# A change to a kernel

A Trainium2 kernel in Tile. Each change is traced through the code before it is run; then its result is given, and at the end why.

## The inputs

From the reference program:

~~~python
D_MODEL = 1024
BATCH = 1
SEQ = 1024
DEPTH = 1
CHUNK = 64
HEAD_DIM = 64
MIX_WIDTH = D_MODEL
A_HEADS = (MIX_WIDTH // 2) // HEAD_DIM
A_KV_HEADS = 2
A_GROUP = A_HEADS // A_KV_HEADS
A_WINDOW = 128
A_BAND_CHUNKS = -(-A_WINDOW // CHUNK) + 1
B_HEADS = (MIX_WIDTH - A_HEADS * HEAD_DIM) // HEAD_DIM
B_LEFT_CHUNKS = 8
B_BAND_CHUNKS = B_LEFT_CHUNKS + 1
B_MAX_REL = 128
D_FF = 4 * D_MODEL
EPS = 1e-6
NEG_INF = -1e30
QA_W = A_HEADS * HEAD_DIM
KA_W = A_KV_HEADS * HEAD_DIM
QB_W = B_HEADS * HEAD_DIM
PROJ_W = QA_W + 2 * KA_W + 3 * QB_W
kernel_name = "hybrid_swa_sink_chunk_relpos_block"
_drawn_inputs = setup_inputs
def setup_inputs(seed: int = 0) -> dict:
    key = jax.random.key(seed)
    ks = jax.random.split(key, 13)
    f32 = jnp.float32
    def nrm(k, shape, scale):
        return jax.random.normal(k, shape, f32) * scale
    return {
        "x": nrm(ks[0], (BATCH, SEQ, D_MODEL), 1.0),
        "norm1_g": 1.0 + nrm(ks[1], (DEPTH, D_MODEL), 0.02),
        "w_in": nrm(ks[2], (DEPTH, D_MODEL, PROJ_W), D_MODEL ** -0.5),
        "sinks_a": nrm(ks[3], (DEPTH, A_HEADS), 0.5),
        "rel_bias_b": nrm(ks[4], (DEPTH, B_HEADS, 2 * B_MAX_REL + 1), 0.1),
        "out_norm_a_g": 1.0 + nrm(ks[5], (DEPTH, QA_W), 0.02),
        "out_norm_b_g": 1.0 + nrm(ks[6], (DEPTH, QB_W), 0.02),
        "w_out": nrm(ks[7], (DEPTH, MIX_WIDTH, D_MODEL), MIX_WIDTH ** -0.5),
        "norm2_g": 1.0 + nrm(ks[8], (DEPTH, D_MODEL), 0.02),
        "w_ff1": nrm(ks[9], (DEPTH, D_MODEL, D_FF), D_MODEL ** -0.5),
        "w_ff2": nrm(ks[10], (DEPTH, D_FF, D_MODEL), D_FF ** -0.5),
        "final_norm_g": 1.0 + nrm(ks[11], (D_MODEL,), 0.02),
    }
def setup_inputs(seed=0):
    import zlib
    import numpy as np
    out = dict(_drawn_inputs(seed))
    spreads = {}
    factors = {'out_norm_a_g': 5.267, 'out_norm_b_g': 5.081, 'norm2_g': 3.961, 'final_norm_g': 2.823}
    for name, (base, spread) in spreads.items():
        noise = np.random.default_rng([zlib.crc32(name.encode()), seed]).standard_normal(out[name].shape)
        drawn = base * np.exp(spread * noise) if base else spread * noise
        out[name] = __import__('jax').numpy.asarray(drawn.astype(out[name].dtype))
    for name, factor in factors.items():
        out[name] = (out[name] * factor).astype(out[name].dtype)
    return out
~~~

## The kernel

This version passes the check below.

~~~python
from contextlib import ExitStack
import concourse.bass as bass
import concourse.tile as tile
from concourse import mybir
from concourse._compat import with_exitstack
from concourse.masks import make_identity
F32 = mybir.dt.float32
F32R = mybir.dt.float32r
AF = mybir.ActivationFunctionType
ALU = mybir.AluOpType
PSUM = bass.MemoryType.PSUM
DRAM = bass.MemoryType.DRAM
P = 128
SEQ = 1024
D = 1024
NK = D // P
TB = SEQ // P
HALF = 512
DFF = 4096
NQ = DFF // (4 * P)
HD = 64
EPS = 1e-6
NEG = -1e30
BIG = 3e38
QA0, KA0, VA0, QB0, KB0, VB0 = 0, 512, 640, 768, 1280, 1792
NPAGES = 35
GQ = 2
AHEAD1 = 2
AT_ONCE = 3
AHEAD2 = 2
LOAD2 = 3
LOOK_AHEAD = 2
START_FILL = 3
A_FILL = 7
B_FILL = (11, 14)
LAST_FILL = ((12, 9), (12, 10))
NEXT_AT = {(4, 2): (1, 2), (6, 4): (1, 1, 2, 2), (10, 4): (1, 3, 4, 7)}
POOL_NORM = ((1, 0), (1, 1))
@with_exitstack
def kernel_body(
    ctx: ExitStack,
    tc: tile.TileContext,
    x: bass.AP,
    xT: bass.AP,
    norm1_g: bass.AP,
    w_in: bass.AP,
    sinks: bass.AP,
    relb: bass.AP,
    dist: bass.AP,
    og: bass.AP,
    w_out: bass.AP,
    norm2_g: bass.AP,
    w_ff1: bass.AP,
    w_ff2: bass.AP,
    final_g: bass.AP,
    out: bass.AP,
):
    nc = tc.nc
    cp = ctx.enter_context(tc.tile_pool(name="cp", bufs=1))
    main = ctx.enter_context(tc.tile_pool(name="main", bufs=1))
    cv = ctx.enter_context(tc.tile_pool(name="cv", bufs=1))
    small = ctx.enter_context(tc.tile_pool(name="small", bufs=4))
    dp = ctx.enter_context(tc.tile_pool(name="dp", bufs=1, space=DRAM))
    def f(ap):
        return ap.bitcast(F32)
    def page(shape, name, dt=F32R):
        return main.tile(shape, dt, tag="pg", bufs=NPAGES, name=name)
    def stage(shape, name, dt=F32):
        return main.tile(shape, dt, tag="ws", bufs=3, name=name)
    ident = cp.tile([P, P], F32, name="ident")
    make_identity(nc, ident)
    ones = cv.tile([P, 1], F32, name="ones")
    nc.vector.memset(ones, 1.0)
    eps4 = cv.tile([P, 1], F32, name="eps4")
    nc.vector.memset(eps4, EPS / 4)
    nsink = cv.tile([P, 8], F32, name="nsink")
    psink = cv.tile([P, 8], F32, name="psink")
    ogc = cv.tile([P, 8], F32, name="ogc")
    g1c = cv.tile([P, 8], F32, name="g1c")
    nc.scalar.dma_start(g1c, norm1_g)
    warm = cv.tile([P, 1], F32, name="warm")
    nc.scalar.activation(warm, eps4, AF.Sqrt)
    small.tile([P, 120], F32, tag="pad", bufs=1, name="pad")
    last_load = [None]
    def load(dst, src, mark=False):
        ins = nc.sync.dma_start(dst, src)
        if last_load[0] is not None:
            dep = mybir.DependencyInfo(mybir.DependencyClass.NoSync, mybir.DependencyReason.DATA)
            tc.add_manual_dep(ins.ins, last_load[0], dep, reason="program order")
        if mark:
            last_load[0] = ins.ins.name
    pe_order = {"on": False, "last": None}
    def pe(ins):
        if pe_order["on"]:
            if pe_order["last"] is not None:
                dep = mybir.DependencyInfo(mybir.DependencyClass.NoSync, mybir.DependencyReason.DATA)
                tc.add_manual_dep(ins.ins, pe_order["last"], dep, reason="program order")
            pe_order["last"] = ins.ins.name
    def matmul(*args, **kw):
        pe(nc.tensor.matmul(*args, **kw))
    def transpose(*args):
        pe(nc.tensor.transpose(*args))
    def split_l(engine, lo, full, hi):
        engine.tensor_tensor(lo, full, f(hi), ALU.subtract)
    def rstd(ss, n, width, name, r=None):
        if r is None:
            r = small.tile([P, width], F32, tag=f"rs{width}", name=f"r_{name}")
        u = small.tile([P, width], F32, tag=f"ru{width}", bufs=2, name=f"u_{name}")
        w = small.tile([P, width], F32, tag=f"rw{width}", bufs=2, name=f"w_{name}")
        q = small.tile([P, width], F32, tag=f"rq{width}", bufs=2, name=f"q_{name}")
        nc.scalar.activation(u, ss, AF.Sqrt, bias=eps4, scale=1.0 / (4 * n))
        nc.vector.tensor_scalar(w, ss, 1.0 / (4 * n), EPS / 4, ALU.mult, ALU.add)
        nc.vector.reciprocal(q, u)
        if width == 1:
            nc.vector.tensor_scalar(w, w, q, u, ALU.mult, ALU.add)
        else:
            nc.vector.tensor_tensor(w, w, q, ALU.mult)
            nc.vector.tensor_tensor(w, w, u, ALU.add)
        nc.vector.reciprocal(r, w)
        return r
    def mm3(ps, a, b, start, stop, shared=False):
        matmul(ps, a[0], b[0], start=start, stop=False, skip_group_check=shared)
        matmul(ps, a[0], b[1], start=False, stop=False, skip_group_check=shared)
        matmul(ps, a[1], b[0], start=False, stop=stop, skip_group_check=shared)
    def load_weight(src, shape, name, low_engine, cuts=1, pieces=1):
        st = stage(shape, f"st_{name}")
        w = [page(shape, f"w{hl}_{name}") for hl in range(2)]
        def steps():
            n = shape[1] // cuts
            for i in range(0, shape[1], n):
                load(st[:, i : i + n], src[:, i : i + n])
                for j in range(i, i + n, n // pieces):
                    c = slice(j, j + n // pieces)
                    nc.scalar.activation(w[0][:, c], st[:, c], AF.Copy)
                    split_l(low_engine, w[1][:, c], st[:, c], w[0][:, c])
                yield
        if cuts > 1:
            return w, steps()
        for _ in steps():
            pass
        return w
    def dram(shape, name):
        return dp.tile(shape, F32, tag=name, name=name)
    yd = dram([8, P, 2, 2, HALF], "yd")
    hB = [dram([P, 2, D], f"hB{n}") for n in range(TB // 2)]
    ud = [[dram([P, 2, HALF], f"ud{n}_{p}") for p in range(1, 8)] for n in range(NQ)]
    ap_ = ExitStack()
    sp_ = ExitStack()
    sp = sp_.enter_context(tc.tile_pool(name="sp", bufs=1))
    sps = sp_.enter_context(tc.tile_pool(name="sps", bufs=1, space=PSUM))
    r1 = cv.tile([P, TB], F32, name="r1")
    R1 = page([P, SEQ], "R1", F32)
    xT_src = xT.rearrange("(k p) s -> p k s", p=P)
    nT = [[[page([P, 2, HALF], f"nT{t}{hl}{g}") for g in range(4)] for hl in range(2)] for t in range(2)]
    xs = {}
    def load_xT(t, k):
        if k % 2 == 0:
            xs[t] = sp.tile([P, 2, HALF], F32, tag="xs", bufs=6, name=f"xs{t}{k // 2}")
        src = xs[t][:, k % 2]
        nc.sync.dma_start(src, xT_src[:, k, t * HALF : (t + 1) * HALF])
        gain = g1c[:, k : k + 1]
        hi, lo = (nT[t][hl][k // 2][:, k % 2] for hl in range(2))
        nc.scalar.activation(hi, src, AF.Copy, scale=gain)
        nc.vector.scalar_tensor_tensor(lo, src, gain, f(hi), ALU.mult, ALU.subtract)
    def token_scales(t):
        ss = small.tile([P, 4], F32, tag="ss4", name=f"ss1_{t}")
        for b in range(4):
            tb = 4 * t + b
            xr = sp.tile([P, D], F32, tag="xr", bufs=4, name=f"xr{tb}")
            load(xr, x[tb * P : (tb + 1) * P, :], True)
            nc.scalar.activation(xr, xr, AF.Square, accum_out=ss[:, b : b + 1])
        rstd(ss, D, 4, f"n1_{t}", r1[:, 4 * t : 4 * t + 4])
    def scales_along(t):
        tp = sps.tile([P, HALF], F32, tag="r", bufs=2, name=f"r1_{t}")
        for b in range(4):
            transpose(tp[:, b * P : (b + 1) * P], r1[:, 4 * t + b : 4 * t + b + 1].to_broadcast([P, P]), ident)
        nc.scalar.activation(R1[:, t * HALF : (t + 1) * HALF], tp, AF.Copy)
    def project(acc, w, t, ks=range(NK)):
        for k in ks:
            n = [nT[t][hl][k // 2][:, k % 2, :] for hl in range(2)]
            mm3(acc, (w[0][:, k], w[1][:, k]), n, k == 0, k == NK - 1)
    def place(acc, kind, name, dst, t, low_engine):
        if name == "vA":
            st = page([P, 2, HALF], f"ts_{name}_{t}")
        else:
            st = main.tile([P, 2, HALF], F32R, tag="tst", bufs=2, name=f"ts_{name}_{t}")
        c = slice(t * HALF, (t + 1) * HALF)
        if kind == "v":
            nc.vector.tensor_tensor(f(st[:, 0]), acc, R1[:, c], ALU.mult)
            return lambda *where: turn_v(st, name, dst, t, *where)
        if kind[0] == "q":
            nc.vector.scalar_tensor_tensor(f(st[:, 1]), acc, HD**-0.5, R1[:, c], ALU.mult, ALU.mult)
        else:
            nc.vector.tensor_tensor(f(st[:, 1]), acc, R1[:, c], ALU.mult)
        nc.scalar.activation(st[:, 0], f(st[:, 1]), AF.Copy)
        split_l(low_engine, st[:, 1], f(st[:, 1]), st[:, 0])
        for hl in range(2):
            for s in range(2):
                src = f(st[s * HD : (s + 1) * HD, hl])
                if kind == "q":
                    nc.sync.dma_start(f(dst[s][hl * HD : (hl + 1) * HD, c]), src)
                else:
                    for rep in range(2):
                        nc.sync.dma_start(f(dst[2 * hl + s][rep * HD : (rep + 1) * HD, c]), src)
    def turn_v(st, name, dst, t, psum, tag, bufs):
        tp = psum.tile([P, 4, 2, HD], F32, tag=tag, bufs=bufs, name=f"vt_{name}_{t}")
        for b in range(4):
            transpose(tp[:, b].rearrange("p a c -> p (a c)"), f(st[:, 0, b * P : (b + 1) * P]), ident)
        hi = dst[t][:, :, :, :HD]
        nc.scalar.activation(hi, tp, AF.Copy)
        split_l(nc.vector, dst[t][:, :, :, HD:], tp, hi)
    def proj_weight(c0, name, low_engine, *cuts):
        return load_weight(w_in[:, c0 : c0 + P].rearrange("(k p) c -> p k c", p=P), [P, NK, P], name, low_engine, *cuts)
    def new_q(name):
        return [page([P, SEQ], f"Q{name}{s}") for s in range(2)]
    def new_k(name):
        return [page([P, SEQ], f"K{name}{s}") for s in range(4)]
    def new_v(name):
        return [page([P, 4, 2, 2 * HD], f"V{name}{t}") for t in range(2)]
    def in_proj(c0, kind, name, dst, new):
        w = proj_weight(c0, name, nc.gpsimd)
        yield
        later = None
        for t in range(2):
            acc = aps.tile([P, HALF], F32, tag="w", bufs=3, name=f"ip_{name}_{t}")
            for k in range(NK):
                project(acc, w, t, (k,))
                if k == 2 and later:
                    later(aps, "w", 3)
                if k == NK - 1:
                    if t == 0:
                        dst.extend(new(name))
                    later = place(acc, kind, name, dst, t, nc.gpsimd)
                yield
        if later:
            yield
            yield
            later(aps, "w", 3)
    dve, pool = nc.vector, nc.gpsimd
    KA, VA, Q = new_k("A"), new_v("A"), new_q("A0")
    first = [("k", KA0, "kA", KA), ("q", QA0, "qA0", Q), ("v", VA0, "vA", VA)]
    def load_steps(plan):
        for work in plan:
            if isinstance(work, int):
                load_xT(0, work)
            else:
                next(work)
    pe_order["on"] = True
    wk, k_steps = proj_weight(KA0, "kA", dve, 4)
    wq, q_steps = proj_weight(QA0, "qA0", dve, 4)
    load_steps([0, k_steps, 1, q_steps, 2, k_steps, 3, q_steps, 4, k_steps, 5, q_steps, 6, k_steps, 7, q_steps])
    wts = [wk, wq, proj_weight(VA0, "vA", pool)]
    token_scales(0)
    for k in range(NK):
        load_xT(1, k)
    token_scales(1)
    load(psink, sinks.partition_broadcast(P))
    load(ogc, og)
    def first_acc(n, t):
        return sps.tile([P, HALF], F32, tag=f"ip{n}{t}", bufs=1, name=f"ip_{first[n][2]}_{t}")
    def first_place(n, t, acc):
        kind, _, name, dst = first[n]
        return place(acc, kind, name, dst, t, nc.vector)
    accs = [first_acc(n, 0) for n in range(3)]
    for n, ks in [(n, (k, k + 1)) for k in range(0, NK, 2) for n in range(2)] + [(2, range(NK))]:
        project(accs[n], wts[n], 0, ks)
    accs0, accs = accs, [first_acc(n, 1) for n in range(3)]
    project(accs[0], wts[0], 1, (0, 1))
    scales_along(0)
    turns = [first_place(n, 0, accs0[n]) for n in range(3)]
    project(accs[0], wts[0], 1, range(2, NK))
    project(accs[1], wts[1], 1)
    Qs = [Q, [], [], []]
    ahead_A1 = in_proj(QA0 + P, "q", "qA1", Qs[1], new_q)
    next(ahead_A1)
    project(accs[2], wts[2], 1, (0, 1))
    turns[2](sps, "r", 2)
    project(accs[2], wts[2], 1, (2, 3))
    scales_along(1)
    first_place(0, 1, accs[0])
    first_place(1, 1, accs[1])
    project(accs[2], wts[2], 1, range(4, NK))
    turn_last = first_place(2, 1, accs[2])
    sp_.close()
    aps = ap_.enter_context(tc.tile_pool(name="aps", bufs=1, space=PSUM, reuse_waits="tile"))
    at = ap_.enter_context(tc.tile_pool(name="at", bufs=1, reuse_waits="tile"))
    padF = [at.tile([P, 2, 2 * P], F32R, name=f"padF{i}") for i in range(1)]
    padL = [at.tile([P, 2, 2 * P], F32R, name=f"padL{i}") for i in range(2)]
    for T in padF:
        nc.gpsimd.memset(f(T[:, :, P:]), 0.0)
    for T in padL:
        nc.gpsimd.memset(f(T[:, :, :P]), 0.0)
    pad_count = [0, 0]
    def window(kind, i):
        nb = min(i, 1 if kind == "A" else 4) + 1
        return i - nb + 1, nb * P
    def scores(kind, i, Q, K, S):
        k0, n = window(kind, i)
        if n > 512:
            parts = [(S[:, 0, :320], 0, 320), (S[:, 1, :320], 320, 320)]
        else:
            w = max(n, 2 * P)
            parts = [(S[:, 0, :w], 0, w)]
        for hl in range(2):
            for dst, o, w in parts:
                matmul(
                    dst, Q[:, i * P : (i + 1) * P], K[hl][:, k0 * P + o : k0 * P + o + w],
                    start=hl == 0, stop=hl == 1,
                )
    def exponentials(kind, i, bias, init, S, pr, nm, sm):
        k0, n = window(kind, i)
        w = (2 if kind == "A" else 5) * P
        bs = bias[:, w - n : w]
        if n > 512:
            v = lambda a: a.rearrange("p (a b) -> p a b", a=2)
            nc.vector.tensor_tensor_reduce(v(pr[:, :n]), S[:, :, :320], v(bs), -1.0, init, ALU.add, ALU.min, nm)
        else:
            nc.vector.tensor_tensor_reduce(pr[:, :n], S[:, 0, :n], bs, -1.0, init, ALU.add, ALU.min, nm)
        nc.scalar.activation(pr[:, :n], pr[:, :n], AF.Exp, bias=nm, scale=-1.0, accum_out=sm)
        return k0, n, pr
    def stats(name):
        return [small.tile([P, 4], F32, tag=t, name=f"{t}_{name}") for t in ("nm", "sm", "rc")]
    def split_transposed(tp, T, lo, hi):
        nc.scalar.activation(T[:, 0, lo:hi], tp, AF.Copy)
        split_l(nc.vector, T[:, 1, lo:hi], tp, T[:, 0, lo:hi])
    sq = {}
    class Pair:
        def __init__(self, kind, j, Q, K, V, y=None):
            self.kind, self.j, self.Q, self.K, self.V, self.y = kind, j, Q, K, V, y
            self.m = j if kind == "A" else 4 + j
            self.bias, self.out = [], {}
        def biases(self):
            if self.bias:
                return self.bias
            for s in range(2):
                h = 2 * self.j + s
                b = at.tile([P, 5 * P], F32, tag="bias", bufs=2, name=f"b_{self.kind}{h}")
                if self.kind == "A":
                    far = b[:, 2 * P : 4 * P]
                    nc.sync.dma_start(far, dist)
                    nc.gpsimd.tensor_scalar(b[:, : 2 * P], far, 2.0 ** -(h + 1), None, ALU.mult)
                else:
                    nc.sync.dma_start(b, relb[h])
                    nc.gpsimd.memset(b[:HD, 5 * P - HD :], NEG)
                    nc.gpsimd.memset(b[HD:, :HD], NEG)
                self.bias.append(b)
            return self.bias
        def rows(self, t):
            if t not in self.out:
                self.out[t] = (
                    at.tile([P, HALF], F32, tag="Y", bufs=2, name=f"Y{self.m}_{t}"),
                    at.tile([P, HALF], F32, tag="yc", bufs=1, name=f"yc{self.m}_{t}"),
                )
            return self.out[t]
        def finish(self, t):
            Y, yc = self.out[t]
            c = slice(t * HALF, (t + 1) * HALF)
            if self.j == 0 and t == 0:
                sq[self.kind] = page([P, SEQ], f"sq{self.kind}", F32)
            acc = sq[self.kind][:, c]
            if self.j == 0:
                nc.gpsimd.tensor_tensor(acc, Y, Y, ALU.mult)
            elif self.m == 7 and t == 1:
                nc.scalar.activation(yc, Y, AF.Square)
                nc.vector.tensor_tensor(acc, acc, yc, ALU.add)
            else:
                y2 = page([P, HALF], f"y2{t}_{self.m}", F32)
                nc.gpsimd.tensor_tensor(y2, Y, Y, ALU.mult)
                nc.gpsimd.tensor_tensor(acc, acc, y2, ALU.add)
            if self.y is None:
                y = page([P, 2, HALF], f"y{t}_{self.m}")
                split_y(y, Y, self.m)
                nc.sync.dma_start(yd[self.m, :, t], f(y))
            else:
                split_y(self.y[t], Y, self.m)
    class UnitA:
        def __init__(self, pair, i0):
            self.pair, self.i0, self.name = pair, i0, f"A{pair.j}_{i0}"
            self.first = [lambda s=s: self.score(s) for s in range(2)]
            self.second = [lambda: self.turn(0), lambda: self.turn(1), lambda: self.apply(0), lambda: self.apply(1)]
            self.P = {}
            self.T = {}
            self.banks = [[x for x in ((i0 - 1, (0,)), (i0 + 1, (1,))) if x[0] >= 0], [(i0, (0, 1))]]
        def score(self, s):
            p, j = self.pair, self.pair.j
            if s == 0:
                self.nm, self.sm, self.rc = stats(self.name)
                self.S = aps.tile([P, 2, 2, 2 * P], F32, tag="S", bufs=2, name=f"S_{self.name}")
            pt = at.tile([P, 5 * P], F32, tag="P", bufs=6, name=f"P_{self.name}_{s}")
            h = 2 * j + s
            for b in range(2):
                scores("A", self.i0 + b, p.Q[s], p.K[j // 2 :: 2], self.S[:, s, b : b + 1])
            for b in range(2):
                c = slice(2 * s + b, 2 * s + b + 1)
                self.P[b, s] = exponentials(
                    "A", self.i0 + b, p.biases()[s], nsink[:, h : h + 1],
                    self.S[:, s, b : b + 1], pt[:, b * 2 * P : (b + 1) * 2 * P], self.nm[:, c], self.sm[:, c],
                )
            if s == 0:
                return
            es = self.S[:, 0, 0, :4]
            for s in range(2):
                c = slice(2 * s, 2 * s + 2)
                nc.scalar.activation(es[:, c], self.nm[:, c], AF.Exp, bias=psink[:, 2 * j + s : 2 * j + s + 1])
            nc.vector.tensor_tensor(self.sm, self.sm, es, ALU.add)
            nc.vector.reciprocal(self.rc, self.sm)
            for (b, s), (k0, n, q) in self.P.items():
                engine = nc.gpsimd if (b, s) in POOL_NORM else nc.vector
                engine.tensor_scalar(q[:, :n], q[:, :n], self.rc[:, 2 * s + b : 2 * s + b + 1], None, ALU.mult)
        def turn(self, u):
            tp = aps.tile([P, HALF], F32, tag="w", bufs=3, name=f"pt_{self.name}_{u}")
            T = self.T[u] = at.tile([P, 2, HALF], F32R, tag="PT", bufs=3, name=f"T_{self.name}_{u}")
            col = 0
            for kb, qs in self.banks[u]:
                for b in qs:
                    for s in range(2):
                        k0, _, q = self.P[b, s]
                        transpose(tp[:, col : col + P], q[:, (kb - k0) * P : (kb - k0 + 1) * P], ident)
                        col += P
            split_transposed(tp[:, :col], T, 0, col)
        def apply(self, u):
            p = self.pair
            if u == 0:
                self.av = aps.tile([P, 2, 2, P], F32, tag="av", bufs=1, name=f"av_{self.name}")
            av = self.av.rearrange("p a b c -> p (a b c)")
            col = 0
            for n, (kb, qs) in enumerate(self.banks[u]):
                w = 2 * P * len(qs)
                for hl in range(2):
                    matmul(
                        av[:, qs[0] * 2 * P : qs[0] * 2 * P + w], p.V[kb // 4][:, kb % 4, p.j // 2],
                        self.T[u][:, hl, col : col + w],
                        start=u == 0 and n == 0 and hl == 0, stop=u == 1 and hl == 1, skip_group_check=True,
                    )
                col += w
            if u == 0:
                return
            ym, yc = p.rows(self.i0 // 4)
            c = slice(self.i0 % 4 * P, (self.i0 % 4 + 2) * P)
            v = lambda a: a.rearrange("p (a b) -> p a b", a=2)
            for s in range(2):
                row = slice(s * HD, (s + 1) * HD)
                nc.scalar.activation(v(yc[row, c]), self.av[HD:, :, s, :], AF.Copy)
                nc.vector.tensor_tensor(v(ym[row, c]), self.av[:HD, :, s, :], v(yc[row, c]), ALU.add)
            if self.i0 % 4 == 2:
                p.finish(self.i0 // 4)
    class UnitB:
        def __init__(self, pair, s, t):
            self.pair, self.s, self.t, self.h = pair, s, t, 2 * pair.j + s
            self.i0, self.name = 4 * t, f"B{self.h}_{t}"
            self.kbs = list(range(max(0, self.i0 - 4), self.i0 + 4))
            self.first = [lambda b=b: self.score(b) for b in range(4)]
            self.second = [lambda n=n: self.step(n) for n in range(len(self.kbs) + 2)]
            self.P = {}
            self.T = {}
        def score(self, b):
            p, h = self.pair, self.h
            if b == 0:
                self.nm, self.sm, self.rc = stats(self.name)
            c = slice(b, b + 1)
            S = aps.tile([P, 2, 512], F32, tag="S", bufs=2, name=f"S_{self.name}_{b}")
            pt = at.tile([P, 5 * P], F32, tag="P", bufs=6, name=f"P_{self.name}_{b}")
            scores("B", self.i0 + b, p.Q[self.s], p.K[self.s :: 2], S)
            k0, n, q = self.P[self.i0 + b] = exponentials(
                "B", self.i0 + b, p.biases()[self.s], BIG, S, pt, self.nm[:, c], self.sm[:, c],
            )
            nc.vector.reciprocal(self.rc[:, c], self.sm[:, c])
            nc.vector.tensor_scalar(q[:, :n], q[:, :n], self.rc[:, c], None, ALU.mult)
        def step(self, n):
            if n < len(self.kbs):
                self.turn(self.kbs[n])
            if n > 1:
                self.apply(self.kbs[n - 2])
        def span(self, kb):
            return range(max(kb, self.i0), min(kb + 4, self.i0 + 3) + 1)
        def turn(self, kb):
            qs = self.span(kb)
            w = len(qs) * P
            tp = aps.tile([P, HALF], F32, tag="w", bufs=3, name=f"pt_{self.name}_{kb}")
            for n, i in enumerate(qs):
                k0, _, q = self.P[i]
                transpose(tp[:, n * P : (n + 1) * P], q[:, (kb - k0) * P : (kb - k0 + 1) * P], ident)
            c0 = (qs[0] - self.i0) * P
            if w == P:
                front = c0 == 0
                pads = padF if front else padL
                T = pads[pad_count[front] % len(pads)]
                pad_count[front] += 1
                lo = 0 if front else P
                c0 -= lo
                split_transposed(tp[:, :w], T, lo, lo + P)
                w = 2 * P
            else:
                T = at.tile([P, 2, HALF], F32R, tag="PT", bufs=3, name=f"T_{self.name}_{kb}")
                split_transposed(tp[:, :w], T, 0, w)
            self.T[kb] = (T, c0, w)
        def apply(self, kb):
            p = self.pair
            first, last = kb == self.kbs[0], kb == self.kbs[-1]
            if first:
                self.av = aps.tile([P, HALF], F32, tag="av", bufs=1, name=f"av_{self.name}")
            T, c0, w = self.T[kb]
            for hl in range(2):
                matmul(
                    self.av[:, c0 : c0 + w], p.V[kb // 4][:, kb % 4, self.s], T[:, hl, :w],
                    start=first and hl == 0, stop=last and hl == 1, skip_group_check=True,
                )
            if not last:
                return
            ym, yc = p.rows(self.t)
            row = slice(self.s * HD, (self.s + 1) * HD)
            nc.scalar.activation(ym[row], self.av[:HD], AF.Copy)
            nc.scalar.activation(yc[row], self.av[HD:], AF.Copy)
            if self.s:
                engine = nc.vector if p.m == 7 and self.t == 1 else nc.gpsimd
                engine.tensor_tensor(ym, ym, yc, ALU.add)
                p.finish(self.t)
    def split_y(y, src, m):
        gain = ogc[:, m : m + 1]
        nc.scalar.activation(y[:, 0], src, AF.Copy, scale=gain)
        nc.vector.scalar_tensor_tensor(y[:, 1], src, gain, f(y[:, 0]), ALU.mult, ALU.subtract)
    def new_y(m):
        return [page([P, 2, HALF], f"y{t}_{m}") for t in range(2)]
    def group_rstd(kind, psum, tag, bufs, r):
        ps = psum.tile([P, TB], F32, tag=tag, bufs=bufs, name=f"ss_{kind}")
        for tb in range(TB):
            matmul(ps[:, tb : tb + 1], sq[kind][:, tb * P : (tb + 1) * P], ones, start=True, stop=True)
        return rstd(ps, HALF, TB, f"g{kind}", r)
    nc.vector.tensor_scalar(nsink, psink, -1.0, None, ALU.mult)
    def load_y(m):
        y = new_y(m)
        for t in range(2):
            nc.sync.dma_start(f(y[t]), yd[m, :, t])
        return y
    def out_weight(m):
        return load_weight(w_out[m * P : (m + 1) * P, :], [P, D], f"o{m}", pool, 1, 2)
    hres = {}
    def out_proj_step(ps, ys, ws, q, tb, c):
        y = ys[q][tb // 4][:, :, tb % 4 * P : (tb % 4 + 1) * P]
        mm3(ps, (y[:, 0], y[:, 1]), [v[:, c] for v in ws[q]], q == 0, q == 3)
    class Filler:
        def __init__(self):
            self.queue = []
            self.due = 0.0
        def add(self, name, work, started=False):
            self.queue.append([name, work, started])
        def ready(self, n):
            for item in self.queue[:n]:
                if not item[2]:
                    next(item[1])
                    item[2] = True
        def step(self):
            while self.queue:
                self.ready(2)
                try:
                    next(self.queue[0][1])
                    return
                except StopIteration:
                    self.queue.pop(0)
        def steps(self, n):
            self.due += n
            while self.due >= 1:
                self.due -= 1
                self.step()
        def finish(self, name):
            while any(q[0] == name for q in self.queue):
                self.step()
    def interleave(unit, nexts, n_fill):
        rows = len(unit.second)
        at_row = NEXT_AT.get((rows, len(nexts)), [n * rows // len(nexts) for n in range(len(nexts))])
        done = 0
        for r, work in enumerate(unit.second):
            work()
            while done < len(nexts) and at_row[done] <= r:
                nexts[done]()
                done += 1
            fill.steps(n_fill / rows)
    def out_proj_a():
        ys, ws = [], []
        for m in range(4):
            ys.append(load_y(m))
            ws.append(out_weight(m))
        yield
        for tb in range(TB):
            h = hres[tb] = page([P, D], f"h{tb}", F32)
            nc.sync.dma_start(h, x[tb * P : (tb + 1) * P, :])
            for dh in range(2):
                c = slice(dh * HALF, (dh + 1) * HALF)
                ps = aps.tile([P, HALF], F32, tag="w", bufs=3, name=f"op_A_{tb}_{dh}")
                for q in range(4):
                    out_proj_step(ps, ys, ws, q, tb, c)
                    if q == 3:
                        nc.vector.scalar_tensor_tensor(h[:, c], ps, rA[:, tb : tb + 1], h[:, c], ALU.mult, ALU.add)
                    yield
    fill = Filler()
    units = []
    fill.add("A1", ahead_A1, True)
    for j in range(4):
        if j > 1:
            fill.add(f"A{j}", in_proj(QA0 + j * P, "q", f"qA{j}", Qs[j], new_q))
        pair = Pair("A", j, Qs[j], KA, VA)
        units += [(UnitA(pair, i0), f"A{j}", A_FILL) for i0 in range(0, TB, 2)]
    y7 = new_y(7)
    for j in range(4):
        Q, K, V = [], [], []
        fill.add(f"B{j}", in_proj(KB0 + j * P, "k", f"kB{j}", K, new_k))
        fill.add(f"B{j}", in_proj(QB0 + j * P, "q", f"qB{j}", Q, new_q))
        fill.add(f"B{j}", in_proj(VB0 + j * P, "v", f"vB{j}", V, new_v))
        pair = Pair("B", j, Q, K, V, y7 if j == 3 else None)
        units += [(UnitB(pair, s, t), f"B{j}", B_FILL[t] if j < 3 else LAST_FILL[t][s]) for t in range(2) for s in range(2)]
    fill.add("out", out_proj_a())
    ahead = []
    def look_ahead(n):
        while len(ahead) < n and todo:
            unit, name, _ = todo.pop(0)
            fill.finish(name)
            ahead.append(unit)
            yield from unit.first
    todo = list(units)
    ys, ws = [], []
    for n, piece in enumerate(look_ahead(LOOK_AHEAD)):
        piece()
        fill.steps(START_FILL)
        if n == 1:
            turn_last(aps, "w", 3)
    for unit, name, n_fill in units:
        if unit.name == "B2_0":
            rA = group_rstd("A", aps, "w", 3, None)
        ahead.remove(unit)
        if unit is units[-1][0]:
            for m in (4, 5, 6):
                ys.append(load_y(m))
                ws.append(out_weight(m))
        interleave(unit, list(look_ahead(LOOK_AHEAD if unit.name[0] == "A" else 1)), n_fill)
    fill.finish("out")
    rB = small.tile([P, TB], F32, tag="rB", bufs=1, name="rB")
    for m in (7,):
        ys.append(load_y(m) if m < 7 else y7)
        ws.append(out_weight(m))
    ap_.close()
    mp_ = ExitStack()
    mp = mp_.enter_context(tc.tile_pool(name="mp", bufs=1, reuse_waits="tile"))
    mps = mp_.enter_context(tc.tile_pool(name="mps", bufs=1, space=PSUM, reuse_waits="tile"))
    def flat(t):
        return t.rearrange("p a b -> p (a b)")
    def page2(shape, name, dt=F32):
        return mp.tile(shape, dt, tag="pg2", bufs=10, name=name)
    def tst(shape, name):
        return main.tile(shape, F32, tag="tst", bufs=2, name=name)
    def pair_psum(name):
        return mps.tile([P, 2, HALF], F32, tag="ab", bufs=3, name=name)
    g2b = mp.tile([P, D], F32, tag="gb", name="g2b")
    nc.sync.dma_start(g2b, norm2_g.partition_broadcast(P))
    opb = {}
    def out_proj_b(tb, qs):
        if 0 in qs:
            opb[tb] = pair_psum(f"op_B_{tb}")
        for q in qs:
            for dh in range(2):
                out_proj_step(opb[tb][:, dh], ys, ws, q, tb, slice(dh * HALF, (dh + 1) * HALF))
            turn()
    rows = {}
    def rows2(tb):
        h = hres.pop(tb)
        ps = flat(opb.pop(tb))
        nc.vector.scalar_tensor_tensor(ps, ps, rB[:, tb : tb + 1], h, ALU.mult, ALU.add)
        ss = small.tile([P, 1], F32, tag="ss", name=f"ss2_{tb}")
        nc.scalar.activation(h, ps, AF.Square, accum_out=ss)
        r = rstd(ss, D, 1, f"n2_{tb}")
        nc.scalar.activation(h, ps, AF.Copy)
        nc.sync.dma_start(hB[tb // 2][:, tb % 2], h)
        if tb % 4 < 2:
            rows[tb] = main.tile([P, 2, HALF], F32, tag="tst", bufs=2, name=f"n2_{tb}")
        else:
            rows[tb] = page([P, 2, HALF], f"n2_{tb}", F32)
        nc.vector.scalar_tensor_tensor(flat(rows[tb]), ps, r, g2b, ALU.mult, ALU.mult)
    X, F, S = {}, {}, {}
    turns = []
    def turn():
        if turns:
            for work in turns.pop(0):
                work()
    def part(n):
        return slice(n * 2 * P, (n + 1) * 2 * P)
    def turned(half, d, n, g):
        tp = mps.tile([P, 2, 2 * P], F32, tag="tp", bufs=2, name=f"tp_{half}{d}_{n}{g}")
        for k in range(2):
            for b in range(2):
                src = rows[4 * half + 2 * n + b][:, d]
                transpose(tp[:, k, b * P : (b + 1) * P], src[:, (2 * g + k) * P : (2 * g + k + 1) * P], ident)
        return tp
    def operand(p, n, g, src, engine):
        if p not in X:
            X[p] = [[page([P, 2, HALF], f"X{p}{hl}{i}") for i in range(2)] for hl in range(2)]
        hi, lo = (X[p][hl][g][:, :, part(n)] for hl in range(2))
        nc.scalar.activation(hi, src, AF.Copy)
        split_l(engine, lo, src, hi)
    def first_half(d, n, g):
        if (d, g) not in F:
            F[d, g] = page2([P, 2, HALF], f"F{d}{g}")
        full = F[d, g][:, :, part(n)]
        nc.scalar.activation(full, turned(0, d, n, g), AF.Copy)
        operand(1 + d, n, g, full, pool)
    def second_half(n, g):
        if g not in S:
            F[2, g] = page([P, 2, HALF], f"F2{g}", F32)
            S[g] = [(page if g else page2)([P, 2, HALF], f"S{i}_{g}", F32) for i in range(4)]
        a11, a12, a22 = (F[d, g][:, :, part(n)] for d in range(3))
        nc.scalar.activation(a22, turned(1, 1, n, g), AF.Copy)
        a21 = turned(1, 0, n, g)
        s1, s2, s3, s4 = (v[:, :, part(n)] for v in S[g])
        dve.tensor_tensor(s1, a21, a22, ALU.add)
        dve.tensor_tensor(s3, a11, a21, ALU.subtract)
        dve.tensor_tensor(s2, s1, a11, ALU.subtract)
        dve.tensor_tensor(s4, a12, s2, ALU.subtract)
    def combined(p, n, g):
        src = F[2, g] if p == 4 else S[g][{5: 0, 6: 1, 7: 2, 3: 3}[p]]
        operand(p, n, g, src[:, :, part(n)], dve)
    def steps(*works):
        turns.append([lambda f=f, a=a: f(*a) for f, *a in works])
    w1s = {}
    def load1(n, blocks=((0, 0), (0, 1), (1, 0), (1, 1))):
        if n < NQ:
            for kh, j in blocks:
                src = w_ff1[kh * HALF : (kh + 1) * HALF, n * HALF + j * 2 * P : n * HALF + (j + 1) * 2 * P]
                w1s[n, kh, j] = (page1 if j else stage)([P, 4, 2 * P], f"w1_{n}_{kh}{j}")
                load(w1s[n, kh, j], src.rearrange("(k p) c -> p k c", p=P))
    def page1(shape, name, dt=F32):
        return page(shape, name, dt)
    def sum_of(a, b, op, name, engine, alloc):
        t = alloc(name)
        engine.tensor_tensor(t, a, b, op)
        return t
    def second_operands(src, made, p, name, engine, alloc):
        if p == 1:
            return src(0, 0)
        if p == 2:
            return src(1, 0)
        if p == 3:
            return src(1, 1)
        a, b = {
            5: lambda: (src(0, 1), src(0, 0)),
            6: lambda: (src(1, 1), made[5]),
            7: lambda: (src(1, 1), src(0, 1)),
            4: lambda: (src(1, 0), made[6]),
        }[p]()
        made[p] = sum_of(a, b, ALU.subtract, name, engine, alloc)
        return made[p]
    def split(full, name, engine, alloc):
        w = [alloc(f"{name}{hl}", hl) for hl in range(2)]
        nc.scalar.activation(w[0], full, AF.Copy)
        split_l(engine, w[1], full, w[0])
        return w
    wops, wsum = {}, {}
    def prepare1(n, p, at):
        if n >= NQ or (n, p) in wops:
            return
        made = wsum.setdefault(n, {})
        second = page2 if at < 2 or at > 4 else page1
        t = second_operands(
            lambda i, j: w1s[n, i, j], made, p, f"T{n}_{p}", dve, lambda name: second([P, 4, 2 * P], name)
        )
        wops[n, p] = split(t, f"W{n}_{p}", pool, lambda name, hl: (second if hl else page1)([P, 4, 2 * P], name, F32R))
    chains = {}
    def product1(n, p):
        a, c = chains.setdefault(n, [None, None])
        if p in (1, 5, 2):
            ps = pair_psum(f"f1_{n}_{p}")
            if p == 1:
                chains[n][0] = ps
            if p == 5:
                chains[n][1] = ps
        else:
            ps = c if p == 3 else a
        hi, lo = wops.pop((n, p))
        for u in range(2):
            cols = slice(u * P, (u + 1) * P)
            for k in range(4):
                x2 = [X[p][hl][k // 2][:, k % 2] for hl in range(2)]
                mm3(ps[:, u], (hi[:, k, cols], lo[:, k, cols]), x2, k == 0 and p in (1, 5, 2), k == 3, True)
                if k % 2:
                    turn()
        kept = saved.setdefault(n, {})
        ps = flat(ps)
        if p in (1, 5, 6):
            if p == 5 and n:
                kept[p] = tst([P, 2 * HALF], f"k{n}_{p}")
            else:
                kept[p] = page2([P, 2 * HALF], f"k{n}_{p}")
            nc.scalar.activation(kept[p], ps, AF.Copy)
            return
        v = tst([P, 2 * HALF], f"v{n}") if p == 4 else kept[{3: 6, 7: 5, 2: 1}[p]]
        if p == 7:
            dve.tensor_tensor(v, ps, v, ALU.add)
            dve.scalar_tensor_tensor(v, v, 0.0, v, ALU.max, ALU.mult)
        else:
            if p != 4:
                dve.tensor_tensor(ps, ps, v, ALU.add)
            nc.scalar.activation(v, ps, AF.Relu)
            dve.tensor_tensor(v, ps, v, ALU.mult)
        if p != 4:
            put(n, {3: 2, 7: 4, 2: 1}[p], v)
            return
        u00, u01, u11, u10 = kept[1], kept[6], kept[5], v
        dve.tensor_tensor(u11, u10, u11, ALU.add)
        put(n, 5, u11)
        dve.tensor_tensor(u10, u00, u10, ALU.subtract)
        put(n, 7, u10)
        dve.tensor_tensor(u00, u11, u00, ALU.subtract)
        put(n, 6, u00)
        dve.tensor_tensor(u01, u01, u00, ALU.subtract)
        put(n, 3, u01)
    def put(n, p, v):
        nc.sync.dma_start(flat(ud[n][p - 1]), v)
    saved = {}
    order1 = [(0, 1), (0, 2), (1, 1)] + [(0, p) for p in (5, 6, 3, 7, 4)]
    order1 += [(1, p) for p in (5, 6, 3, 7, 2, 4)]
    order1 += [(n, p) for n in range(2, NQ) for p in (1, 5, 6, 3, 7, 2, 4)]
    out_proj_b(0, range(3))
    out_proj_b(1, range(3))
    group_rstd("B", mps, "tp", 2, rB)
    out_proj_b(0, (3,))
    out_proj_b(1, (3,))
    rows2(0)
    rows2(1)
    load1(0)
    for tb in range(2, TB):
        if tb in (3, 5):
            for d in range(2):
                for g in range(2):
                    steps((first_half, d, tb // 4, g))
        if tb == 7:
            for g in range(2):
                steps((second_half, 0, g))
        out_proj_b(tb, range(4))
        rows2(tb)
        if tb in (4, 5):
            prepare1(0, tb - 3, tb - 4)
        if tb == 5:
            load1(1, ((0, 0),))
    prepare1(1, 1, 2)
    load1(1, ((0, 1), (1, 0), (1, 1)))
    for g in range(2):
        steps((combined, 5, 0, g), (combined, 6, 0, g))
    steps()
    steps()
    for g in range(2):
        steps((second_half, 1, g), (combined, 5, 1, g), (combined, 6, 1, g))
    steps()
    for p in (3, 7, 4):
        for n in range(2):
            steps((combined, p, n, 0), (combined, p, n, 1))
    u2s, w2s = {}, {}
    def load2u(n, p):
        u2s[n, p] = page([P, 2, HALF], f"u{n}_{p}", F32)
        nc.sync.dma_start(u2s[n, p], ud[n][p - 1])
    def load2w(n, i, j):
        if (n, i, j) not in w2s:
            w2s[n, i, j] = page([P, 2, HALF], f"w2_{n}_{i}{j}", F32)
            src = w_ff2[n * HALF + i * 2 * P : n * HALF + (i + 1) * 2 * P, j * HALF : (j + 1) * HALF]
            nc.sync.dma_start(w2s[n, i, j], src.rearrange("(a p) c -> p a c", p=P))
        return w2s[n, i, j]
    reads = {
        1: ((0, 0),), 5: ((0, 1), (0, 0)), 6: ((1, 1),), 3: ((1, 1),), 7: ((1, 1), (0, 1)), 2: ((1, 0),), 4: ((1, 0),),
    }
    order2 = []
    for g in range(NQ // GQ):
        for p in (1, 5, 6, 3, 7, 2, 4) if g < NQ // GQ - 1 else (1, 2, 5, 6, 3, 7, 4):
            order2 += [(g, p, g * GQ + n) for n in range(GQ)]
    def fetch2(at):
        if at < len(order2):
            _, p, n = order2[at]
            load2u(n, p)
            for ij in reads[p]:
                load2w(n, *ij)
    ops2, made_b, ready2 = {}, {}, set()
    def prepare2(at):
        if at >= len(order2) or order2[at][1:] in ready2:
            return
        _, p, n = order2[at]
        ready2.add((p, n))
        high = lambda name, hl: (page if at <= 3 * GQ else page3)([P, 2, HALF], name, F32R)
        third = lambda name, hl: stage([P, 2, HALF], name, F32R) if hl and at > AHEAD2 else high(name, hl)
        temp = lambda name: page([P, 2, HALF], name, F32)
        a = u2s.pop((n, p))
        b = second_operands(lambda i, j: w2s[n, i, j], made_b.setdefault(n, {}), p, f"Z{n}_{p}", dve, temp)
        ops2[n, p] = split(a, f"U{n}_{p}", pool if p in (1, 2, 3, 4) else dve, high), split(b, f"V{n}_{p}", dve, third)
    for at, (n, p) in enumerate(order1):
        if p == 3 and n > 0:
            load1(n + 1)
        ahead1 = at + (AHEAD1 + 1 if at < AT_ONCE else AHEAD1)
        if ahead1 < len(order1):
            prepare1(*order1[ahead1], ahead1)
        product1(n, p)
        if n == NQ - 1:
            if p == 6:
                for i in range(LOAD2):
                    fetch2(i)
            if p in (3, 7, 2):
                prepare2({3: 0, 7: 1, 2: 2}[p])
    mp_.close()
    fp = ctx.enter_context(tc.tile_pool(name="fp", bufs=1, reuse_waits="tile"))
    fps = ctx.enter_context(tc.tile_pool(name="fps", bufs=1, space=PSUM, reuse_waits="tile"))
    def page3(shape, name, dt=F32):
        return fp.tile(shape, dt, tag="pg3", bufs=10, name=name)
    acc = {}
    def load_acc(i, j):
        for n in range(2):
            acc[i, j, n] = page([P, 2, HALF], f"C{i}{j}{n}", F32)
            nc.sync.dma_start(acc[i, j, n], hB[2 * i + n][:, :, j * HALF : (j + 1) * HALF])
    gfb = fp.tile([P, D], F32, tag="gb", name="gfb")
    banks, gains = {}, []
    def product2(g, p, n):
        first, last = n == g * GQ, n == (g + 1) * GQ - 1
        chain = "a" if p in (1, 6, 7, 4) else "b" if p == 2 else "c"
        if first and p in (1, 5, 2) and (g, p) != (0, 5):
            for ch in ("c", "a") if (g, p) == (0, 1) else chain:
                banks[ch] = [
                    fps.tile([P, 2, HALF], F32, tag=f"{'ab'[(ch != 'a') ^ g % 2]}{b}", bufs=1, name=f"f2_{g}_{ch}_{b}")
                    for b in range(2)
                ]
        ps = banks[chain]
        (uh, ul), (wh, wl) = ops2.pop((n, p))
        for q in range(4):
            c = slice(q * P, (q + 1) * P)
            for i in range(2):
                mm3(
                    ps[q // 2][:, q % 2], (uh[:, i, c], ul[:, i, c]), (wh[:, i], wl[:, i]),
                    first and i == 0 and p in (1, 5, 2), last and i == 1, True,
                )
        return last
    into = {1: (0, 0), 5: (1, 1), 6: (0, 1), 3: (0, 1), 7: (1, 1), 2: (0, 0), 4: (1, 0)}
    def add_up(p, q2):
        ps = banks["a" if p in (1, 6, 7, 4) else "b" if p == 2 else "c"][q2]
        c = acc[(*into[p], q2)]
        nc.vector.tensor_tensor(flat(c), flat(ps), flat(c), ALU.add)
    def final(tb):
        i, n, b = tb // 4, tb % 4 // 2, tb % 2
        h = [acc[i, j, n][:, b] for j in range(2)]
        tmp = page([P, D], f"fo_{tb}", F32)
        cs = [slice(j * HALF, (j + 1) * HALF) for j in range(2)]
        last = tb == 7
        base = eps4
        u, w, q, r = (small.tile([P, 1], F32, tag=f"{t}f", name=f"{t}f_{tb}") for t in "uwqr")
        for j in (1, 0):
            ss = small.tile([P, 1], F32, tag="ssf", bufs=6, name=f"ssf_{tb}_{j}")
            nc.scalar.activation(tmp[:, cs[j]], h[j], AF.Square, accum_out=ss)
            if j or last:
                (pool if j else dve).tensor_tensor(tmp[:, cs[j]], h[j], gfb[:, cs[j]], ALU.mult)
            if j:
                base = small.tile([P, 1], F32, tag="bsf", bufs=4, name=f"bsf_{tb}")
                dve.tensor_scalar(base, ss, 1.0 / (4 * D), EPS / 4, ALU.mult, ALU.add)
        nc.scalar.activation(u, ss, AF.Sqrt, bias=base, scale=1.0 / (4 * D))
        dve.tensor_scalar(w, ss, 1.0 / (4 * D), base, ALU.mult, ALU.add)
        yield
        dve.reciprocal(q, u)
        dve.tensor_scalar(w, w, q, u, ALU.mult, ALU.add)
        dve.reciprocal(r, w)
        if last:
            dve.tensor_scalar(tmp[:, cs[0]], tmp[:, cs[0]], r, None, ALU.mult)
        else:
            dve.scalar_tensor_tensor(tmp[:, cs[0]], h[0], r, gains[0][:, cs[0]], ALU.mult, ALU.mult)
        nc.scalar.activation(tmp[:, cs[1]], tmp[:, cs[1]], AF.Copy, scale=r)
        for j in range(2):
            nc.sync.dma_start(out[tb * P : (tb + 1) * P, cs[j]], tmp[:, cs[j]])
        yield
    finals = []
    def start_final(tb):
        finals.append(final(tb))
        next(finals[-1])
    def end_final():
        next(finals.pop(0))
    for at, (g, p, n) in enumerate(order2[:-GQ]):
        fetch2(at + LOAD2)
        prepare2(at + AHEAD2)
        if at in (0, 1, 3, 5):
            load_acc(*into[{0: 1, 1: 5, 3: 6, 5: 4}[at]])
        if at == 6:
            nc.sync.dma_start(gfb, final_g.partition_broadcast(P))
        if product2(g, p, n):
            for q2 in range(2):
                add_up(p, q2)
        if (g, p) == (NQ // GQ - 1, 3) and n % GQ == GQ - 1:
            gains.append(fps.tile([P, D], F32, tag=f"{'ab'[1 ^ g % 2]}0", bufs=1, name="gains"))
            nc.scalar.activation(gains[0], gfb, AF.Copy)
        if (g, p) == (NQ // GQ - 1, 7):
            tb = 2 * (n % GQ)
            start_final(tb)
            start_final(tb + 1)
            end_final()
            end_final()
    g, p, n0 = order2[-GQ]
    for q in (0, 2, 1, 3):
        for n in range(n0, n0 + GQ):
            (uh, ul), (wh, wl) = ops2[n, p]
            c = slice(q * P, (q + 1) * P)
            for i in range(2):
                mm3(banks["a"][q // 2][:, q % 2], (uh[:, i, c], ul[:, i, c]), (wh[:, i], wl[:, i]), False, n > n0 and i == 1, True)
        h = acc[1, 0, q // 2][:, q % 2]
        nc.vector.tensor_tensor(h, banks["a"][q // 2][:, q % 2], h, ALU.add)
        if finals:
            end_final()
        start_final(4 + q)
    end_final()
_INS = [
    "x", "xT", "norm1_g", "w_in", "sinks_a", "relb", "dist", "og", "w_out", "norm2_g", "w_ff1", "w_ff2", "final_norm_g",
]
def _lay_out(inputs):
    import numpy as np
    a = {n: np.ascontiguousarray(v) for n, v in inputs.items()}
    rel = a["rel_bias_b"][0]
    far = np.repeat(rel[:, 256:], 512, axis=1)
    ext = np.concatenate([far, rel[:, 255:0:-1]], axis=1)
    band = np.stack([ext[:, 127 - p : 127 - p + 640] for p in range(128)], axis=1)
    d = -np.abs(128 + np.arange(128)[:, None] - np.arange(256)[None, :]).astype(np.float32)
    d[:64, 192:] = NEG
    d[64:, :64] = NEG
    og = np.concatenate([a["out_norm_a_g"][0], a["out_norm_b_g"][0]]).reshape(8, 128).T
    lay = {
        "x": a["x"][0], "xT": a["x"][0].T, "norm1_g": a["norm1_g"][0].reshape(8, 128).T, "w_in": a["w_in"][0], "sinks_a": a["sinks_a"][0],
        "relb": band, "dist": d, "og": og, "w_out": a["w_out"][0], "norm2_g": a["norm2_g"][0],
        "w_ff1": a["w_ff1"][0], "w_ff2": a["w_ff2"][0], "final_norm_g": a["final_norm_g"],
    }
    return {n: np.ascontiguousarray(lay[n]) for n in _INS}
def build(arrays):
    import concourse.bacc as _bacc
    nc = _bacc.Bacc("TRN2", target_bir_lowering=False, num_devices=1)
    args = [nc.dram_tensor(f"in_{n}_dram", arrays[n].shape, F32, kind="ExternalInput").ap() for n in _INS]
    args.append(nc.dram_tensor("out_0_dram", (SEQ, D), F32, kind="ExternalOutput").ap())
    with tile.TileContext(nc, schedule_with_timeline_sim=True) as tc:
        kernel_body(tc, *args)
    return nc
def kernel(**inputs):
    from concourse.bass_utils import run_bass_kernel_spmd as _run
    arrays = _lay_out(inputs)
    nc = build(arrays)
    r = _run(nc, [{f"in_{n}_dram": v for n, v in arrays.items()}], core_ids=[0])
    return r.results[0]["out_0_dram"].reshape(1, SEQ, D)
~~~

## The check

Each version is built for the chip and then run in the instruction-level simulator with its race detector on. The run must end, and the outputs must be finite and agree with the reference within bounds. A version can fail by a data race, a semaphore race, a deadlock, NaN or inf, wrong values, a read of memory that it has not written, or a refusal by the build. The simulator fills memory that was never written with NaN and refuses most reads of bytes that still belong to an earlier tile. Tile gives a tile its slot at its first write; tiles of one tag take their slots in the order in which the code first writes them, while other ready work may be reordered; a deadlock over slots is found when the kernel is built. The race detector takes semaphore waits and drains, with what follows from them, as order. Queue order serves between TensorE's matmuls and transposes, except in the row-tile case below; on another engine it does not order a compute instruction's write after an earlier compute instruction's read, whatever the distance. It also counts as data races, when nothing orders them, two engines on one PSUM bank and 32-partition quadrant, reads included; two matmuls from different row tiles of one tiling mode into one bank and quadrant; and two Pool instructions in which different Q7 cores both read or both write the same 16 partitions, the cores being counted from each operand's start partition. A wait on an engine's compute instruction covers its earlier compute instructions. Most reads of SBUF or PSUM bytes last written under another tensor's name are refused, padding included.

## Change 1, to the kernel above

~~~diff
--- before.py
+++ after.py
@@ -26,7 +26,7 @@
 NPAGES = 35
 GQ = 2
 AHEAD1 = 2
-AT_ONCE = 3
+AT_ONCE = 4
 AHEAD2 = 2
 LOAD2 = 3
 LOOK_AHEAD = 2
@@ -756,7 +756,7 @@
         if n >= NQ or (n, p) in wops:
             return
         made = wsum.setdefault(n, {})
-        second = page2 if at < 2 or at > 4 else page1
+        second = page2 if at < 2 or at > 5 else page1
         t = second_operands(
             lambda i, j: w1s[n, i, j], made, p, f"T{n}_{p}", dve, lambda name: second([P, 4, 2 * P], name)
         )
@@ -813,8 +813,8 @@
     def put(n, p, v):
         nc.sync.dma_start(flat(ud[n][p - 1]), v)
     saved = {}
-    order1 = [(0, 1), (0, 2), (1, 1)] + [(0, p) for p in (5, 6, 3, 7, 4)]
-    order1 += [(1, p) for p in (5, 6, 3, 7, 2, 4)]
+    order1 = [(0, 1), (0, 2), (1, 1), (1, 2)] + [(0, p) for p in (5, 6, 3, 7, 4)]
+    order1 += [(1, p) for p in (5, 6, 3, 7, 4)]
     order1 += [(n, p) for n in range(2, NQ) for p in (1, 5, 6, 3, 7, 2, 4)]
     out_proj_b(0, range(3))
     out_proj_b(1, range(3))
~~~

### Trace

1. The diff, hunk by hunk.
- `AT_ONCE` 3 to 4: `ahead1` is `at + 3` for one more trip.
- `prepare1`: the T sum and low half use `page1` (tag "pg", 35 slots) for `at` 2..5, else `page2` (tag "pg2", 10 slots).
- `order1`: (1,2) moves from index 13 to index 3. It touches `wops`, `kept`, PSUM tag "ab" (3 slots), `w1s[1,1,0]` (tag "ws", 3 slots) and the `turns` queue.

2. Is every product prepared before `wops.pop`? New order: 0 (0,1), 1 (0,2), 2 (1,1), 3 (1,2), 4..8 (0,5/6/3/7/4), 9..13 (1,5/6/3/7/4). Indices 0..2 are prepared before the loop. Trips 0..3 prepare 3..6, trip 4 repeats 6 and returns, trip 5 prepares 7, trip 53 prepares 55. None is missed. `made[5]` precedes 6 and `made[6]` precedes 4.

3. Inputs of (1,2). `src(1, 0)` is `w1s[1,1,0]`, loaded by `load1(1, ((0, 1), (1, 0), (1, 1)))` before the loop. `kept[1]` comes from trip 2. `X[2]` is complete after `first_half`. The product takes its own `pair_psum` with `start` at `k == 0`, and `ps[:, u]` is one bank per `u`, so chain bits are untouched. At p=4, `u00` is still written after p=2. Values hold.

4. `turns` timing. Each product pops 4 entries, and 11 are queued: 2 combined, 2 empty, 2 `second_half`, 1 empty, 6 for p 3, 7, 4. That list adds to 13, so 13 is the count. Trips 0..2 pop 12 and trip 3 pops the last. `X[5]` is first read at trip 4, a trip later than before, fully written.

5. Tag "ws". Order: `w1s[0,0,0]`, `[0,1,0]`, `[1,0,0]`, `[1,1,0]`. The fourth needs one slot freed. `[0,1,0]` is read again by prepare (0,4) on trip 6. `[0,0,0]` is last read by T0_5. The T0_5 subtract writes a "pg" tile and reads loaded data only.

6. The prepare of (1,2) on trip 0 now reads `[1,1,0]` and is traced before T0_5 (trip 1). Do they wait on each other? Before the change the reader came at trip 11. "pg" first writes in code order: W1_2 hi, W1_2 lo (trip 0, `at` = 3 gives `page1` for both), then the pages of trip 0's turns, then T0_5 (trip 1, `at` = 4, `second` is `page1`). Tiles of one tag are first written in code order.

7. Releases of the three held "ws" slots:
- `w1s[0,0,0]`: read by the W0_1 split and by `5: (src(0, 1), src(0, 0))`, which writes T0_5 on "pg", after W1_20.
- `w1s[0,1,0]`: read by W0_2 and by `4: (src(1, 0), made[6])`, which writes T0_4 at `ahead1` = 8 on "pg2". It needs T0_6 ("pg" at 5), which needs T0_5.
- `w1s[1,0,0]`: read by W1_1 and by T1_5 at index 9 on "pg2". Earlier "pg2" writes include T0_7 (index 7), T0_4 (index 8), and `k0_5`, so it also sits behind T0_5. Its low split W1_51 is not needed for the release, but T1_5's own first write follows T0_4's.

8. Are other "ws" tiles present? The `st_` stages of `out_weight` are freed after their splits, so all three slots pass to the w1 blocks named. In the passing code `[1,1,0]` also waits, but T0_5 depended on nothing that read it.

9. The cycle: the load into `w1s[1,1,0]` needs a "ws" slot; each slot needs T0_5 written; T0_5's first write follows W1_20's on "pg"; `nc.scalar.activation(w[0], full, AF.Copy)` for W1_20 reads `w1s[1,1,0]`. Could `[1,1,0]` take a slot before one of the other three? It is written fourth in code order within its tag, and none of the three is released earlier. The cycle holds on every schedule.

10. Remaining places. Tag "ab": f1_0_1 is held as chain a from trip 1 to 8, f1_1_1 from trip 2, and f1_0_2, f1_1_2, f1_0_5 pass through the third slot in turn; f1_1_5 follows the release of chains. No cycle there. Here "trip 1" should read trip 0. Pool sizes are unchanged, since tile shapes and `bufs` stay. No new operand type or engine appears. Pressure on "pg" rises by held low halves; the total is not formed.

11. Weighing. Indices, inputs and accumulation flags close in steps 2 to 4. The slot cycle of step 9 is certain, given first writes in code order per tag, and a deadlock over slots is found at build time, before any simulated access. The forecast is a deadlock.

Verdict before the run: it deadlocks (chance of passing: 7 in 100).

### Result

The version deadlocked.

~~~text
DeadlockException: Deadlock detected!
Tile w1_1_10_5117 (needed by I-5118, InstDMACopy from kernel.py::86) is waiting for a slot of tag 'ws' of pool 'main' (bufs=3); all of that tag's slots are held by w1_0_00_4731, w1_0_10_4735, w1_1_00_4987.
If the tiles on a line above must be live at the same time, raise bufs= for their tag or give some of them another tag.
  line 1036, in kernel: nc = build(arrays)
  line 1030, in build: with tile.TileContext(nc, schedule_with_timeline_sim=True) as tc:
~~~

## Trying a fix

Step 9 found it: w1_1_10 is step 9's fourth "ws" block, and w1_0_00, w1_0_10 and w1_1_00 hold the bufs=3 slots named. A repair must trace T0_5 before W1_2's split; swapping two preparations does so without another page.

~~~diff
--- before.py
+++ after.py
@@ -889,5 +889,5 @@
         if p == 3 and n > 0:
             load1(n + 1)
-        ahead1 = at + (AHEAD1 + 1 if at < AT_ONCE else AHEAD1)
+        ahead1 = {0: 4, 1: 3}.get(at, at + (AHEAD1 + 1 if at < AT_ONCE else AHEAD1))
         if ahead1 < len(order1):
             prepare1(*order1[ahead1], ahead1)
~~~

T0_5 now precedes W1_2 on "pg", so w1_0_00 can be released and w1_1_10 loaded. Trip 0 fills "pg" to 24 + 3 + 8 = 35. By the four pages of X4 the tag has made 52 first writes and needs 17 releases; products up to (0,6) and earlier combinations supply them without later pages. On "pg2", `k0_5` waits behind W0_3's low half, but (0,6) does not need it. The main risk is a miscount. Chance of passing: 84 in 100.

The patched version passed the check.

The run confirms that preparing (0,5) before (1,2) removes the deadlock; the patched version was not run on a chip. The patch cures the fault for the check, keeps the product order, and prepares (1,2) on trip 1 instead of trip 0. In the forecast, "the tag has made 52 first writes" is false: 24 tiles live before the loop plus 28 first writes make 52. "A repair must trace T0_5 before W1_2's split" is too strict: the message also names more slots or another tag, neither of which was tried.

## Why change 1 failed

The deciding rule is the check's stated one: tiles of one tag are first written in code order. It turns a "ws" wait into a cycle through "pg", since T0_5 is the last reader of `w1s[0,0,0]`.

In the original kernel the same load waited, but T0_5 was prepared on trip 0, and the first reader of `w1s[1,1,0]` came on trip 10. The cycle is found at build.

On a chip. The build stops while the instructions are being ordered, so no program exists and nothing reaches a chip.

The trace in hindsight. Step 9 decided it, on steps 6 and 7. False: step 4, "11 are queued", then "13 is the count": one `steps` call holds both `combined` works, so 2 + 2 + 2 + 1 + 6 = 13 stands and only 11 is wrong. Also false: step 1, "from index 13", and step 6, "at trip 11": in the original `order1`, (1,2) is at index 12 and (1,4) at 13, so with `at + 2` it was prepared on trip 10; the cycle does not rest on either number. Step 10, "f1_1_5 follows the release of chains. No cycle there" holds, but "from trip 1" is trip 0, corrected there. Step 10's unformed "pg" total is no obstacle in the patched version, which keeps the `at > 5` bound and passed.

To carry over. When a reordering moves the first reader of a tile that is still waiting for a slot, find the last reader of each tile holding that tag's slots and check whether its output, or any write that it needs first, comes after the moved reader's output in the first writes of a shared tag. If that holds for every one of those slots, the order is a deadlock.
